# A change to a kernel

A Trainium2 kernel in raw Bass. Each change is traced through the code before it is run; then its result is given, and at the end why.

## The inputs

From the reference program:

~~~python
D_MODEL = 1024
BATCH = 1
SEQ = 128
DEPTH = 2
DEC_BATCH = 1
DEC_SEQ = 256
PAST_LEN = 128
GRID_W = 64
N_EVEN = (DEPTH + 1) // 2
N_ODD = DEPTH // 2
NORM_EPS = 1e-6
ROPE_BASE = 10000.0
HA = 4
DKA = 128
DVA = 128
GLA_CHUNK = 16
HB = 4
DKB = 128
DVB = 128
MLSTM_CHUNK = 64
HQ_C = 8
HKV_C = 2
G_C = HQ_C // HKV_C
HD_C = 64
WINDOW = 128
BAND_BLOCK = 128
H_D = 8
D_CQ = 384
D_C = 256
NOPE = 64
ROPE = 32
VD = 64
Q_BLOCK = 128
D_FF = -(-8 * D_MODEL // (3 * 256)) * 256
MIX_EVEN = HA * DVA + HB * DVB
MIX_ODD = HQ_C * HD_C + H_D * VD
EVEN_SPLITS = (HA * DKA, HA * DKA, HA * DKA, HA * DVA, HA * DVA, HB * DKB, HB * DKB, HB * DVB, HB * DVB, 4 * HB)
ODD_SPLITS = (HQ_C * HD_C, HKV_C * HD_C, HKV_C * HD_C, D_CQ, D_C, ROPE)
P_EVEN = sum(EVEN_SPLITS)
P_ODD = sum(ODD_SPLITS)
F32 = jnp.float32
kernel_name = 'hybrid_diffusion_prefix_trunk_step'
~~~

The reference program's inputs, by name, type and shape:

~~~text
x_prompt: float32 [1, 128, 1024]
x_sample: float32 [1, 256, 1024]
state_hgrn: float32 [1, 1, 2, 4, 128, 128]
state_mlstm_c: float32 [1, 1, 2, 4, 128, 128]
state_mlstm_n: float32 [1, 1, 2, 4, 128]
state_mlstm_m: float32 [1, 1, 2, 4]
cache_swa_k: float32 [1, 1, 128, 2, 64]
cache_swa_v: float32 [1, 1, 128, 2, 64]
cache_mla_ckv: float32 [1, 1, 128, 256]
cache_mla_krope: float32 [1, 1, 128, 32]
c: float32 [1, 1024]
c_ctx: float32 [1024]
w_in_even: float32 [1, 1024, 4624]
hgrn_lower_bounds: float32 [2, 2, 512]
hgrn_norm_g: float32 [1, 128]
mlstm_gate_bias: float32 [1, 4, 4]
mlstm_norm_g: float32 [1, 128]
w_out_even: float32 [1, 1024, 1024]
w_in_odd: float32 [1, 1024, 1440]
swa_sink: float32 [1, 8]
mla_q_norm_g: float32 [1, 384]
mla_w_uq: float32 [1, 384, 768]
mla_kv_norm_g: float32 [1, 256]
mla_w_uk: float32 [1, 256, 512]
mla_w_uv: float32 [1, 256, 512]
w_out_odd: float32 [1, 1024, 1024]
ada_w: float32 [2, 1024, 6144]
ada_b: float32 [2, 6144]
norm1_g: float32 [2, 1024]
norm2_g: float32 [2, 1024]
ffn_w1: float32 [2, 1024, 2816]
ffn_w3: float32 [2, 1024, 2816]
ffn_w2: float32 [2, 2816, 1024]
final_norm_g: float32 [1024]
~~~

## The kernel

This version passes the check below. Parts that the changes do not touch are left out, as marked.

~~~python
from contextlib import ExitStack
import numpy as np
import concourse.bass as bass
from concourse import mybir
F32 = mybir.dt.float32
F32R = mybir.dt.float32r
I32 = mybir.dt.int32
ALU = mybir.AluOpType
ACT = mybir.ActivationFunctionType
AX = mybir.AxisListType
P = 128
D = 1024
DT = D // P
# ... lines 14 to 18 left out
FF = 2816
FT = FF // P
# ... lines 21 to 27 left out
ROWS = {}
# ... lines 29 to 43 left out
NCONST = _n
def shape_constants():
# ... lines 46 to 52 left out
    rows, cols = (pos // 64).astype(np.float32), (pos % 64).astype(np.float32)
# ... lines 54 to 58 left out
        for a, at in ((0, rows), (1, cols)):
# ... lines 60 to 79 left out
    rep = np.zeros((P, P), np.float32)
# ... lines 81 to 108 stand in the diff
    RAW, SPLIT = 3, 2
    number = {(n, i): u for u, (n, i, _, _) in enumerate(units)}
    native = [n.startswith("ada") for n, _, _, _ in units]
    split_units = [u for u in range(len(units)) if not native[u]]
    split_index = {u: s for s, u in enumerate(split_units)}
    native_index = {u: s for s, u in enumerate(u for u in range(len(units)) if native[u])}
    ctx = ExitStack()
    with ctx:
        def sb(name, shape, dt=F32):
            return ctx.enter_context(nc.sbuf_tensor(name, shape, dt))
# ... lines 119 to 124 left out
        w_hi = [sb(f"w_hi{i}", [P, 2048], F32R) for i in range(SPLIT)]
        w_lo = [sb(f"w_lo{i}", [P, 2048], F32R) for i in range(SPLIT)]
        const = sb("const", [P, NCONST])
# ... lines 128 to 134 stand in the diff
        oml = sb("oml", [P, 8])
        lbt = sb("lbt", [P, 3, 8])
        row_in = sb("row_in", [1, 32])
# ... lines 138 to 150 left out
        (q, PF, SI, kf, kb, SF, PX, Qd, Kd, Am, S0, C0, va, vb, ga, qm, km) = overlay(
            [(n, HB, F32) for n in ("q", "PF", "SI", "kf", "kb", "SF", "PX", "Qd", "Kd")]
            + [("Am", [P, NCH, H, P], F32), ("S0", [P, 2, H, P], F32), ("C0", [P, 2, H, P], F32), ("va", [P, NCH, 512], F32), ("vb", [P, NCH, 512], F32)]
            + [(n, HB, F32) for n in ("ga", "qm", "km")])
# ... lines 155 to 171 left out
        ob = kb
        S1 = flat(q)[:, 0:1024].rearrange("p (d h v) -> p d h v", d=2, h=H)
        Sout = flat(PX)[:, 0:1024].rearrange("p (d h v) -> p d h v", d=2, h=H)
        o_hg = SF
        hm = PX
# ... lines 177 to 196 left out
        class Ring:
            def __init__(self, name, banks):
                self.name, self.banks, self.n, self.at = name, banks, len(banks), {}
                self.done = sem(name + "_filled")
                self.free = [sem(f"{name}{b}_read") for b in banks]
            def fill(self, pe, key):
                m = self.at[key] = len(self.at)
                if m >= self.n:
                    pe.wait_ge(self.free[m % self.n], m // self.n)
                return bank[self.banks[m % self.n]]
            def filled(self, eng, key):
                eng.wait_ge(self.done, self.at[key] + 1)
                return bank[self.banks[self.at[key] % self.n]]
            def read(self, key):
# ... lines 211 to 217 stand in the diff
        S = {}
# ... lines 219 to 234 left out
        release = {}
# ... lines 236 to 249 left out
        marks = {}
        def mark(mm, key):
            marks[key] = len(marks) + 1
            mm.then_inc(S["half_used"], 1)
        jobs, job_tile = [], []
        for kind, base in (("swa", 0), ("mla", 4)):
# ... lines 256 to 264 left out
                for n in range(len(jobs))]
# ... lines 266 to 271 stand in the diff
        @block.tensor
        def _(pe):
            def raw_unit(u):
                pe.wait_ge(raw_in[u % RAW], raw_need[u])
                return raw[u % RAW][:, 0:2048].rearrange("p (k n) -> p k n", k=DT)
            def weight(u, kt, k, c, n=P):
                at = units[u][3] * k + c
# ... lines 279 to 300 left out
            def tokens(key, u, c, n, chunk, k_tiles=DT, x=(h_hi, h_lo), out=None, more=False, last=True):
# ... lines 302 to 309 left out
                for j, (s_hi, s_lo, m_hi, m_lo) in enumerate(terms):
                    pe.matmul(bk[:, at:at + n], s_hi, m_hi, start=j == 0, stop=False)
                    pe.matmul(bk[:, at:at + n], s_hi, m_lo, start=False, stop=False)
                    mm = pe.matmul(bk[:, at:at + n], s_lo, m_hi, start=False, stop=j == k_tiles - 1)
                if last:
                    mm.then_inc(dense.done, 1)
                    release[u] = (dense.done, dense.at[key] + 1)
                return bk
            def turn(ring, key, parts):
                bk = ring.fill(pe, key)
                for at, src in parts:
# ... lines 321 to 342 stand in the diff
                    pe.wait_ge(S["stat_read"], n)
                pe.matmul(bank[4][:, 0:T], ones, sq[:, m % 2, :], start=m == 0, stop=m == DT - 1)\
# ... lines 345 to 351 left out
            def ffn(l, ready, n):
                for f in range(FT):
# ... lines 354 to 360 stand in the diff
                        u = number[(f"down{l}", 2 * m + half)]
                        unit_ready(u)
                        for k in range(11):
                            f = 11 * half + k
                            if m == 0:
                                pe.wait_ge(S["u_ready"], FT * l + f + 1)
                            mm = three(out, [(*weight(u, 11, k, 0), u_hi[:, f, :], u_lo[:, f, :])],
# ... lines 368 to 383 left out
            pe.matmul(out[:, 0:32], ones[0:1, :], row_in[:, :], start=True, stop=True).then_inc(misc.done, 1)
            pe.wait_ge(S["x_in"], 32)
            for c in range(NCH):
                for g in range(2):
# ... lines 388 to 396 stand in the diff
            def level(i):
                pe.wait_ge(S["level_ready"], i + 1)
                for c in range(NCH):
                    out = misc.fill(pe, ("level", i, c))
                    for h in range(H):
                        mm = pe.matmul(out[:, h * P:(h + 1) * P], Kd[:, h, c * P:(c + 1) * P],
# ... lines 403 to 414 left out
            bk = None
# ... lines 416 to 422 stand in the diff
            for i, c in enumerate((0, 0, 1, 2)):
                misc.was_read(pe, ("kfin", i))
                out = misc.fill(pe, ("kv", i))
                for h in range(H):
                    mm = pe.matmul(out[:, h * P:(h + 1) * P], kt4[i][:, h * P:(h + 1) * P],
# ... lines 428 to 433 stand in the diff
                if c == 1:
# ... lines 435 to 438 left out
                for h in range(H):
# ... lines 440 to 442 left out
                    if c:
                        terms.append(((S0 if c == 1 else S1)[:, 0, h, :], Qd[:, h, t]))
                        terms.append(((S1 if c == 1 else S0)[:, 1, h, :], Kd[:, h, t]))
                    for a, (s, m) in enumerate(terms):
# ... lines 447 to 458 stand in the diff
            for d, tri, order in ((0, tri_f, (0, 1, 2)), (1, tri_b, (0, 2, 1))):
                for i, c in enumerate(order):
                    o = out[:, (c * 2 + d) * 4:(c * 2 + d) * 4 + 4]
                    start = d == 0 and c == 0
                    if i == 2:
# ... lines 464 to 469 stand in the diff
            turn(misc, "k_tok", [(h * P, km[:, h, 0:P]) for h in range(H)])
            for h in range(H):
                bk = dense.fill(pe, ("qk", h))
                blocks = [(0, 0), (1, 1), (1, 2), (2, 2)]
                for i, (s, t) in enumerate(blocks):
                    mm = pe.matmul(bk[:, i * P:(i + 1) * P], km[:, h, s * P:(s + 1) * P], qm[:, h, t * P:(t + 1) * P],
                                   start=i == 0, stop=i == 3, skip_group_check=True)
                mm.then_inc(dense.done, 1)
                bk = dense.fill(pe, ("qk10", h))
                pe.matmul(bk[:, 0:P], km[:, h, 2 * P:3 * P], qm[:, h, P:2 * P], start=True, stop=True)\
                    .then_inc(dense.done, 1)
                for d in range(2):
                    j = 2 * h + d
# ... lines 483 to 488 stand in the diff
                    M = rows[:, d, :]
# ... lines 490 to 508 left out
                    for key, lhs, st in ((("num", j), lambda c: vb[:, c, h * P:(h + 1) * P], C0[:, d, h, :]),
# ... lines 510 to 514 left out
                        if d == 0:
                            pe.matmul(bk[:, P:T], lhs(1), a[:, P:T], start=False, stop=False, skip_group_check=True)
                            mm = pe.matmul(bk[:, 2 * P:T], lhs(2), a[:, T:512], start=False, stop=True,
                                           skip_group_check=True)
                        else:
                            pe.matmul(bk[:, P:2 * P], lhs(1), a[:, P:2 * P], start=False, stop=False,
                                      skip_group_check=True)
                            pe.matmul(bk[:, 2 * P:T], lhs(2), a[:, 2 * P:T], start=False, stop=False,
                                      skip_group_check=True)
# ... lines 524 to 529 stand in the diff
                              skip_group_check=True)
# ... lines 531 to 540 stand in the diff
            features(("kc",), in1(2), 0)
# ... lines 542 to 549 left out
            def norm_of(key, k_tiles, n0):
                out = misc.fill(pe, key)
                for k in range(k_tiles):
                    pe.wait_ge(S["cq_sq"], n0 + k + 1)
                    mm = pe.matmul(out[:, 0:T], ones, sq[:, k % 2, :], start=k == 0, stop=k == k_tiles - 1)
                    if k < k_tiles - 1:
                        mark(mm, (key, k))
# ... lines 557 to 562 stand in the diff
                pe.matmul(out[:, 0:TL], matrix, src, start=True, stop=True).then_inc(misc.done, 1)
# ... lines 564 to 635 left out
            def values(n, job):
                kind, heads, t, k0, nk = job
                misc.was_read(pe, ("pT", n))
                first, last = ends[n]
                if first:
                    pv_bank[0] = pvs.fill(pe, ("pv", job_tile[n]))
                for i, h in enumerate(heads):
                    b = h % 2 * 64
                    at = pv_at(n, h)
                    for k in range(nk // P):
                        chunk = k0 // P + k
                        v = (vt[:, chunk, h // 4 * 64:h // 4 * 64 + 64] if kind == "swa"
                             else vm[:, chunk, h * 64:h * 64 + 64])
                        mm = pe.matmul(pv_bank[0][b:b + 64, at:at + P], v,
                                       pT[:, n % 2, (i * nk + k * P):(i * nk + (k + 1) * P)],
                                       start=k == 0 and (i, at) in starts[n], stop=k == nk // P - 1,
                                       skip_group_check=True)
                if last:
                    mm.then_inc(pvs.done, 1)
                else:
                    mark(mm, ("pv", n))
            pv_bank = [None]
            pe_own = [0]
            for n in range(len(jobs) + 2):
                if n < len(jobs):
                    scores(n, jobs[n])
                if 1 <= n <= len(jobs):
# ... lines 663 to 672 stand in the diff
                turn(misc, ("y", m), [(c * P, ht[:, m % 2, c * P:(c + 1) * P]) for c in range(NCH)])
# ... lines 674 to 722 left out
        def _(act):
# ... lines 724 to 729 left out
            def split_to(end):
                while split_at[0] < min(end, len(split_units)):
                    s = split_at[0]
                    u = split_units[s]
                    n = units[u][2] * units[u][3]
                    act.wait_ge(raw_in[u % RAW], raw_need[u])
                    if s >= SPLIT:
                        act.wait_ge(*release[split_units[s - SPLIT]])
                    act.activation(w_hi[s % SPLIT][:, 0:n], raw[u % RAW][:, 0:n], ACT.Copy)\
                        .then_inc(S["hi_ready"], 1)
                    split_at[0] += 1
# ... lines 741 to 743 left out
            def end_of(name, n):
                return split_index[number[(name, n - 1)]] + 1
            def evacuate(ring, key, dst, src, func=ACT.Copy, **kw):
                bk = ring.filled(act, key)
                act.activation(dst, src(bk), func, **kw).then_inc(ring.read(key), 1)
            def square(src, i, sig="sq_ready"):
                act.activation(sq[:, i % 2, :], src, ACT.Square).then_inc(S[sig], 1)
            def norm(n, base, high=True):
                act.wait_ge(S["stat_done"], 8 * (n + 1))
                act.activation(rstd[:, 0, :], bank[4][:, 0:T], ACT.Ln, bias=eps_col[:, :], scale=1.0 / D)\
# ... lines 754 to 759 stand in the diff
                        act.activation(h_hi[:, m, :], ht[:, m % 2, :], ACT.Copy).then_inc(S["hhi_ready"], 1)
# ... lines 761 to 770 left out
            def ffn(l, n):
                end = end_of(f"up{l}", FT)
                for f in range(FT):
                    ahead(f"up{l}", f, end)
                    bk = dense.filled(act, ("gate", l, f))
                    if f >= 2:
                        dense.was_read(act, ("up", l, f - 2))
                    act.activation(sa[:, f % 2, :], bk[:, 0:T], ACT.Silu).then_inc(dense.read(("gate", l, f)), 1)
# ... lines 779 to 785 stand in the diff
            for name, (at, k) in ROWS.items():
                a = I[name]
                src = {1: lambda: a.rearrange("(r e) -> r e", e=P),
# ... lines 789 to 791 left out
                act.dma_start(vec_rows[at:at + k, :], src).then_inc(S["rows_in"], 16)
# ... lines 793 to 810 left out
            act.activation(cond[:, :, 1], col("c_ctx"), ACT.Silu).then_inc(S["cond_ready"], 1)
# ... lines 812 to 816 left out
            for m in range(DT):
# ... lines 818 to 824 stand in the diff
                h = j % 4
                dst, f = ((q, ACT.Silu), (PF, ACT.Sigmoid), (SI, ACT.Sigmoid))[j // 4]
                act.activation(dst[:, h, :], bk[:, 0:T], f).then_inc(dense.read(("in0", j)), 1)
            for j in range(6, 18):
# ... lines 829 to 835 left out
                else:
                    for i in (2 * j, 2 * j + 1):
# ... lines 838 to 843 stand in the diff
            for i in range(2):
                bk = misc.filled(act, ("kv", i))
                act.activation(Sout[:, i, :, :], bk[:, :].rearrange("p (h v) -> p h v", h=H), ACT.Copy)\
                    .then_inc(misc.read(("kv", i)), 1)
            misc.was_read(act, ("kv", 1))
            act.dma_start(O[2].rearrange("b n d h k v -> k (b n d) h v"), Sout).then_inc(S["s_out"], 16)
            def mixer_out(kind, src, n0, base):
                for h in range(H + 1):
                    if h < H:
                        if h >= 2:
                            misc.filled(act, (kind, h - 2))
                        square(src[:, h, :], h, "mo_sq")
                    if h:
                        g = h - 1
                        bk = misc.filled(act, (kind, g))
                        if n0 + g >= 2:
                            act.wait_ge(S["mo_t"], n0 + g - 1)
                        act.activation(rstd[:, g % 2, :], bk[:, 0:T], ACT.Ln, bias=eps_col[:, :], scale=1.0 / P)\
                            .then_inc(misc.read((kind, g)), 1)
                        misc.was_read(act, (kind, g))
                        act.activation(rstd[:, g % 2, :], rstd[:, g % 2, :], ACT.Exp, scale=-0.5)\
                            .then_inc(S["mo_rstd"], 1)
                        act.wait_ge(S["ht_ready"], base + g + 1)
                        act.activation(h_hi[:, base - 8 + g, :], ht[:, g % 2, :], ACT.Copy)\
                            .then_inc(S["hhi_ready"], 1)
# ... lines 869 to 880 left out
            step(act.activation(rows[:, 2:4, :], rows[:, 2:4, :], ACT.Exp, scale=-1.0))
# ... lines 882 to 888 stand in the diff
                evacuate(dense, ("qk", h), QK[:, 0:512], lambda b: b[:, :])
# ... lines 890 to 923 left out
            for dst, src in cache:
# ... lines 925 to 931 stand in the diff
            ahead("in1", 2, end)
# ... lines 933 to 982 left out
            act.activation(out_r[:], bk[:, 3 * P:3 * P + 32], ACT.Copy).then_inc(misc.read(("ctx_cache",)), 1)
            misc.was_read(act, ("ctx_cache",))
            act.dma_start(O[6].rearrange("b n t h e -> (b n t) (h e)"), out_k[:]).then_inc(S["odd_sent"], 16)
# ... lines 986 to 991 stand in the diff
                    scale = 64 ** -0.5 if kind == "swa" else 96 ** -0.5
# ... lines 993 to 1003 left out
                if 1 <= n <= len(jobs):
                    kind, heads, t, k0, nk = jobs[n - 1]
                    w = len(heads) * nk
                    if n >= 3:
                        if ("pv", n - 3) in marks:
                            act.wait_ge(S["half_used"], marks[("pv", n - 3)])
# ... lines 1010 to 1012 left out
                if n >= 2 and ends[n - 2][1]:
# ... lines 1014 to 1020 stand in the diff
            ffn(1, 4)
            norm(4, 0, high=False)
# ... lines 1023 to 1031 left out
        def _(dve):
            own = [0]
            col = lambda name, i=None: (vec[:, ROWS[name][0]:ROWS[name][0] + ROWS[name][1]] if i is None
                                        else vec[:, ROWS[name][0] + i:ROWS[name][0] + i + 1])
            def step(ins):
# ... lines 1037 to 1054 stand in the diff
                g = vec[:, ROWS[f"norm{n % 2 + 1}_g"][0] + 8 * l:][:, 0:8]
                step(dve.tensor_tensor(gain[:, n], gain[:, n], g.unsqueeze(2).to_broadcast([P, 8, 2]), ALU.mult))
            def low(m, base):
# ... lines 1058 to 1064 stand in the diff
                for m in range(DT):
                    if m >= 2:
                        dve.wait_ge(S["h_ready"], base + m - 1)
                    step(dve.tensor_tensor(ht[:, m % 2, :], X[:, m, :], rstd[:, 0, :], ALU.mult))
                    for c, a, b in ((1, 0, TC), (0, TC, T)):
                        ins = dve.tensor_scalar(ht[:, m % 2, a:b], ht[:, m % 2, a:b], gain[:, n, m, c:c + 1],
                                                mod[:, l, 8 * k + m, c:c + 1], ALU.mult, ALU.add)
# ... lines 1072 to 1077 stand in the diff
                for c, a, b in ((1, 0, TC), (0, TC, T)):
                    ins = dve.scalar_tensor_tensor(X[:, m, a:b], bk[:, a:b], mod[:, l, 8 * k + m, c:c + 1],
                                                   X[:, m, a:b], ALU.mult, ALU.add)
                ins.then_inc(dense.read(key), 1)
            def ffn(l):
                def low_u(f):
                    dve.wait_ge(S["uhi_ready"], FT * l + f + 1)
                    dve.tensor_tensor(u_lo[:, f, :], uf[:, f % 2, :], u_hi[:, f, :].bitcast(F32), ALU.subtract)\
                        .then_inc(S["u_ready"], 1)
                for f in range(FT):
                    dense.was_read(dve, ("gate", l, f))
                    bk = dense.filled(dve, ("up", l, f))
                    if f >= 2:
                        dve.wait_ge(S["u_ready"], FT * l + f - 1)
                    dve.tensor_tensor(uf[:, f % 2, :], sa[:, f % 2, :], bk[:, 0:T], ALU.mult)\
                        .then_inc(dense.read(("up", l, f)), 1)
# ... lines 1094 to 1100 stand in the diff
            own[0] += 1
            bk = misc.filled(dve, "vec")
            dve.tensor_copy(vec[:, :], bk[:, 0:NROWS]).then_inc(misc.read("vec"), 1)
            bk = misc.filled(dve, "ada_b")
            dve.tensor_copy(ada_b_col[:, :], bk[:, 0:96]).then_inc(misc.read("ada_b"), 1)
            bk = misc.filled(dve, "rowb")
            dve.tensor_copy(rowb[:, :], bk[:, 0:32]).then_inc(misc.read("rowb"), 1)
            misc.was_read(dve, "rowb")
            step(dve.tensor_scalar(neg_sink[:, :], rowb[:, 0:8], -1.0, None, ALU.mult))
            for c in range(NCH):
                for g in range(2):
                    bk = dense.filled(dve, ("x", c, g))
                    dve.tensor_copy(X[:, 4 * g:4 * g + 4, c * P:(c + 1) * P],
                                    bk[:, :].rearrange("p (j t) -> p j t", j=4)).then_inc(dense.read(("x", c, g)), 1)
# ... lines 1115 to 1119 left out
            step(dve.tensor_tensor(lbt[:, 2, :], lbt[:, 0, :], lbt[:, 1, :], ALU.add))
# ... lines 1121 to 1128 stand in the diff
                    dense.was_read(dve, ("in0", 4 + j))
                    step(dve.tensor_scalar(f[:, h, :], f[:, h, :], oml[:, j:j + 1], lb[:, j:j + 1], ALU.mult, ALU.add))
# ... lines 1131 to 1134 left out
            for i, L in enumerate(LEVELS):
# ... lines 1136 to 1166 left out
                for c in range(NCH):
# ... lines 1168 to 1173 left out
                    else:
                        dve.copy_predicated(Am[:, c], mask.bitcast(I32), b3).then_inc(misc.read(("level", i, c)), 1)
# ... lines 1176 to 1178 left out
                .then_inc(S["kfin_ready"], 1)
# ... lines 1180 to 1186 stand in the diff
                for h in range(H):
                    ins = dve.scalar_tensor_tensor(S1[:, d, h, :], S0[:, d, h, :], tot(h), bk[:, h * P:(h + 1) * P],
# ... lines 1189 to 1194 stand in the diff
                .then_inc(dense.read("gates"), 1)
            dense.was_read(dve, "gates")
            for c in range(NCH):
                bk = dense.filled(dve, ("hg_o", c))
# ... lines 1199 to 1206 stand in the diff
                    dve.scalar_tensor_tensor(ht[:, h % 2, :], src[:, h, :], g, gate[:, h, :], ALU.mult, ALU.mult)\
                        .then_inc(S["ht_ready"], 1)
# ... lines 1209 to 1215 stand in the diff
            dve.wait_ge(S["gates_abs"], 1)
            dve.tensor_tensor(LF, LF, LE, ALU.subtract).then_inc(S["gates_log"], 1)
            bk = misc.filled(dve, "B")
# ... lines 1219 to 1224 stand in the diff
                    .then_inc(misc.read(("rows", c)), 1)
                misc.was_read(dve, ("rows", c))
            sh = 1
            while sh < TL:
                f, g = rows[:, 0, :], rows[:, 1, :]
                step(dve.tensor_copy(row_copy, f))
                for lo, hi in ((0, P), (P, T)):
                    if sh < hi - lo:
# ... lines 1233 to 1238 stand in the diff
            for d in range(2):
# ... lines 1240 to 1245 left out
            for h in range(H):
                for d in range(2):
# ... lines 1248 to 1262 left out
                    dve.tensor_tensor(qs, qm[:, h, P:T], bk[:, 0:TL], ALU.mult).then_inc(misc.read(("ss", j)), 1)
# ... lines 1264 to 1266 left out
                        misc.was_read(dve, "k_tok")
# ... lines 1268 to 1273 stand in the diff
                    step(dve.reciprocal(den, den))
                    bk = misc.filled(dve, ("num", j))
                    dst = hm[:, h, :] if d == 0 else hf
                    dve.tensor_tensor(dst, bk[:, 0:T], den, ALU.mult).then_inc(misc.read(("num", j)), 1)
                    misc.was_read(dve, ("num", j))
                    if d == 0:
                        dve.engine_nop().then_inc(S["h_done"], 1)
# ... lines 1281 to 1297 stand in the diff
                src = cqf[:, k, :] if i == 0 else ckvf[:, k - 3, :]
                g = col("mla_q_norm_g", k) if i == 0 else col("mla_kv_norm_g", k - 3)
                dve.scalar_tensor_tensor(src, src, g, rstd[:, i, :], ALU.mult, ALU.mult).then_inc(S["cq_t"], 1)
# ... lines 1301 to 1329 left out
            for n in range(len(jobs) + 2):
# ... lines 1331 to 1359 left out
                if n >= 2 and ends[n - 2][1]:
                    tile = job_tile[n - 2]
                    dve.wait_ge(S["pv_hi"], list(dict.fromkeys(job_tile)).index(tile) + 1)
# ... lines 1363 to 1373 stand in the diff
            dve.wait_ge(S["rstd_ready"], 5)
            for m in range(DT):
# ... lines 1376 to 1386 left out
def kernel(**inputs):
# ... lines 1388 to 1391 left out
    for name in _INS + ["shape_constants"]:
        a = np.ascontiguousarray(inputs[name] if name in inputs else shape_constants())
        arrays[f"in_{name}"] = a
        I[name] = nc.dram_tensor(f"in_{name}", a.shape, mybir.dt.from_np(a.dtype), kind="ExternalInput").ap()
    for i, shape in enumerate(_OUTS):
        O.append(nc.dram_tensor(f"out_{i}", shape, F32, kind="ExternalOutput").ap())
# ... lines 1398 to 1400 left out
~~~

## The check

Each version is built for the chip and then run in the instruction-level simulator with its race detector on. The run must end, and the outputs must be finite and agree with the reference within bounds. A version can fail by a data race, a semaphore race, a deadlock, NaN or inf, wrong values, a read of memory that it has not written, or a refusal by the build. The simulator fills memory that was never written with NaN and refuses most reads of bytes that still belong to an earlier tile. The race detector takes semaphore waits and drains, with what follows from them, as order. Queue order serves between TensorE's matmuls and transposes, except in the row-tile case below; on another engine it does not order a compute instruction's write after an earlier compute instruction's read, whatever the distance. It also counts as data races, when nothing orders them, two engines on one PSUM bank and 32-partition quadrant, reads included; two matmuls from different row tiles of one tiling mode into one bank and quadrant; and two Pool instructions in which different Q7 cores both read or both write the same 16 partitions, the cores being counted from each operand's start partition. A wait on an engine's compute instruction covers its earlier compute instructions. Most reads of SBUF or PSUM bytes last written under another tensor's name are refused, padding included.

## Change 1, to the kernel above

~~~diff
--- before.py
+++ after.py
@@ -81,28 +81,49 @@
     rep[96:] = np.tile(np.eye(32, dtype=np.float32), (1, 4))
     put("rep", rep)
     return out
+ADA_PLACES = {"start": 4, "norm0": 1, "hgrn_end": 2, "states": 2, "hgrn_norm": 2, "gates": 3, "mlstm": 3,
+              "mlstm_norm": 1, "norm1": 1, "norm2": 1, "projections": 1, "attention": 2, "norm3": 1}
+assert sum(ADA_PLACES.values()) == 24
+def ada_pairs(place):
+    at = 0
+    for name, n in ADA_PLACES.items():
+        if name == place:
+            return range(at, at + n)
+        at += n
+    raise KeyError(place)
 def plan_units():
     units = []
-    add = lambda name, n, kt, cols: units.extend((name, i, kt, cols) for i in range(n))
-    for l in range(2):
-        ada = lambda a, b: units.extend((f"ada{l}", i, DT, 256) for i in range(4 * a, 4 * b))
-        ada(0, 2)
-        if l == 0:
-            add("in0", 18, DT, 256)
-            units.append(("gates", 0, DT, 16))
-            ada(2, 5)
-            add("out0", 4, DT, 256)
-        else:
-            add("in1", 5, DT, 256)
-            units.append(("in1", 5, DT, 160))
-            add("uq", 2, 3, 384)
-            add("uk", 2, 2, 256)
-            add("uv", 2, 2, 256)
-            ada(2, 5)
-            add("out1", 4, DT, 256)
-        add(f"up{l}", FT, DT, 256)
-        ada(5, 6)
-        add(f"down{l}", 16, 11, 128)
+    add = lambda name, n, kt, cols, first=0: units.extend((name, first + i, kt, cols) for i in range(n))
+    def ada(place):
+        units.extend((f"ada{p // 12}", 2 * (p % 12) + i, DT, 256) for p in ada_pairs(place) for i in range(2))
+    ada("start")
+    add("in0", 2, DT, 256)
+    ada("norm0")
+    add("in0", 16, DT, 256, 2)
+    add("gates", 1, DT, 16)
+    add("out0", 2, DT, 256)
+    for place in ("hgrn_end", "states", "hgrn_norm", "gates", "mlstm", "mlstm_norm"):
+        ada(place)
+    add("out0", 2, DT, 256, 2)
+    add("up0", 2, DT, 256)
+    ada("norm1")
+    add("up0", FT - 2, DT, 256, 2)
+    add("down0", 16, 11, 128)
+    add("in1", 2, DT, 256)
+    ada("norm2")
+    add("in1", 3, DT, 256, 2)
+    add("in1", 1, DT, 160, 5)
+    add("uq", 2, 3, 384)
+    ada("projections")
+    add("uk", 2, 2, 256)
+    add("uv", 2, 2, 256)
+    add("out1", 2, DT, 256)
+    ada("attention")
+    add("out1", 2, DT, 256, 2)
+    add("up1", 2, DT, 256)
+    ada("norm3")
+    add("up1", FT - 2, DT, 256, 2)
+    add("down1", 16, 11, 128)
     return units
 def build(nc, I, O):
     units = plan_units()
@@ -128,7 +149,7 @@
         vec = sb("vec", [P, NROWS])
         ada_b_col = sb("ada_b_col", [P, 96])
         cond = sb("cond", [P, DT, 2])
-        ada_row = sb("ada_row", [2, 1024])
+        ada_row = sb("ada_row", [2, 2, 512])
         mod = sb("mod", [P, 2, 48, 2])
         gain = sb("gain", [P, 4, DT, 2])
         lb = sb("lb", [P, 8])
@@ -211,7 +232,8 @@
                 return self.free[self.at[key] % self.n]
             def was_read(self, eng, key):
                 eng.wait_ge(self.read(key), self.at[key] // self.n + 1)
-        dense = Ring("dense", [0, 1, 2, 3])
+        dense = Ring("dense", [0, 1, 2])
+        adas = Ring("ada", [3])
         misc = Ring("misc", [5, 6, 7])
         pvs = Ring("pv", [4])
         STAT = bank[4]
@@ -266,6 +288,8 @@
         def pv_at(n, h):
             kind, heads, t, _, _ = jobs[n]
             return (h - heads[0]) // 2 * P if t == 0 else (t - 1) * P
+        at_jobs = [4 * (i + 1) for i in range(len(ada_pairs("attention")))]
+        fill_after = {n: [p] for n, p in zip(at_jobs, ada_pairs("attention"))}
         starts = []
         for n, (kind, heads, t, _, _) in enumerate(jobs):
             starts.append({(i, 0) for i in range(2)} if t == 0 else ({(0, 0)} if t == 1 else set()))
@@ -321,22 +345,26 @@
                     rows, cols = src.shape
                     tr = pe.transpose(bk[0:cols, at:at + rows], src, const[0:rows, 0:rows])
                 tr.then_inc(ring.done, 1)
-            def modulation(l, first, end):
-                for i in range(first, end):
-                    u = number[(f"ada{l}", i)]
-                    w = raw_unit(u)
-                    out = misc.fill(pe, ("ada", l, i))
-                    for k in range(DT):
-                        mm = pe.matmul(out[0:2, 0:256], cond[:, k, :], w[:, k, :], start=k == 0, stop=k == DT - 1)
-                    mm.then_inc(misc.done, 1)
-                    release[u] = (misc.done, misc.at[("ada", l, i)] + 1)
-                    if i % 4 == 3:
-                        g = i // 4
-                        out = misc.fill(pe, ("mod", l, g))
-                        misc.was_read(pe, ("ada", l, i))
+            def modulation(place, pairs=None):
+                for p in (ada_pairs(place) if pairs is None else pairs):
+                    out = adas.fill(pe, ("ada", p))
+                    for i in range(2):
+                        u = number[(f"ada{p // 12}", 2 * (p % 12) + i)]
+                        w = raw_unit(u)
+                        for k in range(DT):
+                            mm = pe.matmul(out[0:2, 256 * i:256 * i + 256], cond[:, k, :], w[:, k, :],
+                                           start=i == 0 and k == 0, stop=k == DT - 1, skip_group_check=True)
+                        if i == 0:
+                            mark(mm, ("ada", p))
+                            release[u] = (S["half_used"], marks[("ada", p)])
+                    mm.then_inc(adas.done, 1)
+                    release[u] = (adas.done, adas.at[("ada", p)] + 1)
+                    if p % 2:
+                        out = adas.fill(pe, ("mod", p // 2))
                         for j in range(8):
-                            tr = pe.transpose(out[:, 2 * j:2 * j + 2], ada_row[:, j * P:(j + 1) * P], const[0:2, 0:2])
-                        tr.then_inc(misc.done, 1)
+                            tr = pe.transpose(out[:, 2 * j:2 * j + 2],
+                                              ada_row[:, j // 4, j % 4 * P:j % 4 * P + P], const[0:2, 0:2])
+                        tr.then_inc(adas.done, 1)
             def stat(n, m):
                 pe.wait_ge(S["sq_ready"], 8 * n + m + 1)
                 if m == 0 and n:
@@ -354,7 +382,6 @@
                     u = number[(f"up{l}", f)]
                     features(("gate", l, f), u, 0, ready=ready if f == 0 else None)
                     features(("up", l, f), u, P)
-                modulation(l, 20, 24)
                 for m in range(DT):
                     out = dense.fill(pe, ("down", l, m))[:, 0:T]
                     for half in range(2):
@@ -388,9 +415,11 @@
                     turn(dense, ("x", c, g), [(j * P, xtok[:, c, (4 * g + j) * P:(4 * g + j + 1) * P])
                                               for j in range(4)])
             pe.wait_ge(S["cond_ready"], 1)
-            modulation(0, 0, 8)
+            modulation("start", range(0, 2))
             for m in range(DT):
                 stat(0, m)
+            modulation("start", range(2, 4))
+            modulation("norm0")
             in0 = lambda c: (number[("in0", c // 256)], c % 256)
             for j in range(12):
                 features(("in0", j), *in0(j * P), ready=0 if j == 0 else None)
@@ -416,7 +445,7 @@
             for c in range(NCH):
                 bk = tokens("gates", number[("gates", 0)], 0, 16, c, out=None if c == 0 else (bk, 16 * c),
                             last=c == NCH - 1)
-            modulation(0, 8, 20)
+            modulation("hgrn_end")
             pe.wait_ge(S["kfin_ready"], 2)
             for i, (src, c) in enumerate(((SF, 0), (PX, 0), (SF, 1), (PX, 2))):
                 turn(misc, ("kfin", i), [(h * P, src[:, h, c * P:(c + 1) * P]) for h in range(H)])
@@ -428,6 +457,7 @@
                                    va[:, c, h * P:(h + 1) * P], start=h == 0, stop=h == H - 1,
                                    skip_group_check=True)
                 mm.then_inc(misc.done, 1)
+            modulation("states")
             for c in range(NCH):
                 misc.was_read(pe, ("level", len(LEVELS) - 1, c))
             for c in range(NCH):
@@ -447,12 +477,15 @@
                         mm = pe.matmul(o, s, m, start=h == 0 and a == 0, stop=h == H - 1 and a == len(terms) - 1,
                                        skip_group_check=True)
                 mm.then_inc(dense.done, 1)
-            def mix_norm(kind, n0):
+            def mix_norm(kind, n0, place):
+                pairs = ada_pairs(place)
                 for h in range(H):
+                    if h % 2 == 0:
+                        modulation(place, pairs[h // 2:h // 2 + 1])
                     pe.wait_ge(S["mo_sq"], n0 + h + 1)
                     out = misc.fill(pe, (kind, h))
                     pe.matmul(out[:, 0:T], ones, sq[:, h % 2, :], start=True, stop=True).then_inc(misc.done, 1)
-            mix_norm("hg_norm", 0)
+            mix_norm("hg_norm", 0, "hgrn_norm")
             tri_f, tri_b = cst("tri_f"), cst("tri_b")
             pe.wait_ge(S["gates_log"], 1)
             out = misc.fill(pe, "B")
@@ -464,6 +497,7 @@
                         pe.matmul(o, ones, LF[:, order[1], d, :], start=False, stop=False, skip_group_check=True)
                     mm = pe.matmul(o, tri, LF[:, c, d, :], start=start, stop=True, skip_group_check=True)
             mm.then_inc(misc.done, 1)
+            modulation("gates", ada_pairs("gates")[0:1])
             misc.was_read(pe, "B")
             for c in range(NCH):
                 turn(misc, ("rows", c), [(k * P, GB[:, c, k, :]) for k in range(4)])
@@ -483,6 +517,7 @@
                     sel = ident[0:4, h:h + 1].to_broadcast([4, P])
                     big = cst("big_f" if d == 0 else "big_b")
                     if j == 0:
+                        modulation("gates", ada_pairs("gates")[1:])
                         pe.wait_ge(S["rows_done"], 2)
                         pe.wait_ge(S["c0_in"], 16)
                     bk = dense.fill(pe, ("M", j))
@@ -524,6 +559,8 @@
                             mm = pe.matmul(bk[:, P:2 * P], lhs(2), a[:, T:512], start=False, stop=True,
                                            skip_group_check=True)
                         mm.then_inc(misc.done if key[0] == "num" else dense.done, 1)
+                    if d:
+                        modulation("mlstm", ada_pairs("mlstm")[h:h + 1])
                     pe.wait_ge(S["k_in_ready"], j + 1)
                     bk = misc.fill(pe, ("C", j))
                     pe.matmul(bk[:, 0:P], k_in[:, j % 2, :], vb[:, 0, h * P:(h + 1) * P], start=True, stop=True,
@@ -531,10 +568,11 @@
                     at = 127 if d == 0 else 0
                     pe.matmul(bk[0:1, P:2 * P], Ew[:, j % 2, at:at + 1], k_tok[:, h * P:(h + 1) * P],
                               start=False, stop=True, skip_group_check=True).then_inc(misc.done, 1)
-            mix_norm("ml_norm", 4)
+            mix_norm("ml_norm", 4, "mlstm_norm")
             out_projection(0, 8, 1)
+            modulation("norm1")
             ffn(0, 16, 2)
-            modulation(1, 0, 8)
+            modulation("norm2")
             in1 = lambda i: number[("in1", i)]
             for j in range(4):
                 features(("qc", j), in1(j // 2), j % 2 * P, ready=24 if j == 0 else None)
@@ -557,6 +595,7 @@
                 mm.then_inc(misc.done, 1)
             norm_of("cq_norm", 3, 0)
             norm_of("ckv_norm", 2, 3)
+            modulation("projections")
             turn_s, turn_m = cst("swa_turn"), cst("mla_turn")
             def rotate(key, matrix, src):
                 out = misc.fill(pe, key)
@@ -663,10 +702,12 @@
                     turned(n - 1, jobs[n - 1])
                 if n >= 2:
                     values(n - 2, jobs[n - 2])
-            modulation(1, 8, 20)
+                if n in fill_after:
+                    modulation("attention", fill_after[n])
             for tile in dict.fromkeys(job_tile):
                 pvs.was_read(pe, ("pv", tile))
             out_projection(1, None, 3)
+            modulation("norm3")
             ffn(1, 32, 4)
             for m in range(DT):
                 pe.wait_ge(S["y_ready"], m + 1)
@@ -754,6 +795,8 @@
                     .then_inc(S["stat_read"], 1)
                 act.wait_ge(S["stat_read"], n + 1)
                 act.activation(rstd[:, 0, :], rstd[:, 0, :], ACT.Exp, scale=-0.5).then_inc(S["rstd_ready"], 1)
+                if n == 0:
+                    split_to(SPLIT)
                 if high:
                     for m in range(DT):
                         act.wait_ge(S["ht_ready"], base + m + 1)
@@ -779,7 +822,7 @@
                     dense.was_read(act, ("up", l, f))
                     act.activation(u_hi[:, f, :], uf[:, f % 2, :], ACT.Copy).then_inc(S["uhi_ready"], 1)
                 for m in range(DT):
-                    split_to(min(split_index[number[(f"down{l}", 2 * m + 1)]] + SPLIT, end_of(f"down{l}", 16)))
+                    split_to(split_index[number[(f"down{l}", 2 * m + 1)]] + SPLIT)
                     dense.was_read(act, ("down", l, m))
                     squares(n, m)
             act.dma_start(const[:, 0:256], I["shape_constants"][:, 0:256]).then_inc(S["const_in"], 16)
@@ -818,7 +861,6 @@
                 squares(0, m)
             norm(0, 0)
             end = end_of("gates", 1)
-            split_to(SPLIT)
             for j in range(12):
                 ahead("in0", j // 2, end)
                 bk = dense.filled(act, ("in0", j))
@@ -838,6 +880,7 @@
                         dst, f, sc = {4: (ga, ACT.Silu, 1.0), 5: (qm, ACT.Copy, P ** -0.5), 6: (km, ACT.Copy, 1.0),
                                       8: (ob, ACT.Sigmoid, 1.0)}[i // 4]
                         evacuate(dense, ("in0", i), dst[:, i % 4, :], lambda b: b[:, 0:T], f, scale=sc)
+            split_to(split_index[number[("out0", 0)]] + SPLIT)
             act.wait_ge(S["qi_ready"], 2)
             for i in range(4):
                 evacuate(misc, ("kfin", i), kt4[i], lambda b: b[:, :])
@@ -882,7 +925,6 @@
             for d in range(2):
                 act.activation(ss_row[:, d, :], rows[:, d, P:T], ACT.Exp, scale=-1.0, bias=m0_col[:, d:d + 1])\
                     .then_inc(S["rows_done"], 1)
-            split_to(split_index[number[("out0", 0)]] + SPLIT)
             for h in range(H):
                 if h:
                     act.wait_ge(S["A_ready"], 2 * h)
@@ -925,7 +967,6 @@
                 act.dma_start(dst, src).then_inc(S["cache_in"], 16)
             norm(2, 24)
             end = end_of("uv", 2)
-            split_to(split_index[number[("in1", 0)]] + SPLIT)
             for j in range(4):
                 ahead("in1", j // 2, end)
                 evacuate(dense, ("qc", j), qc[:, j, :], lambda b: b[:, 0:T])
@@ -986,6 +1027,7 @@
             act.dma_start(O[7].rearrange("b n t h e -> (b n t) (h e)"), vt[:, 0, :]).then_inc(S["odd_sent"], 16)
             act.dma_start(O[8].rearrange("b n t e -> (b n t) e"), out_c[:]).then_inc(S["odd_sent"], 16)
             act.dma_start(O[9].rearrange("b n t e -> (b n t) e"), out_r[:]).then_inc(S["odd_sent"], 16)
+            split_to(split_index[number[("out1", 0)]] + SPLIT)
             for n in range(len(jobs) + 2):
                 if n < len(jobs):
                     kind, heads, t, k0, nk = jobs[n]
@@ -1014,7 +1056,6 @@
                     tile = job_tile[n - 2]
                     bk = pvs.filled(act, ("pv", tile))
                     act.activation(mix_part(h_hi, tile), mix_bank(bk, tile), ACT.Copy).then_inc(S["pv_hi"], 1)
-            split_to(split_index[number[("out1", 0)]] + SPLIT)
             out_projection(1, 3)
             norm(3, 32)
             act.wait_ge(S["odd_sent"], 64)
@@ -1037,18 +1078,17 @@
                 own[0] += 1
                 ins.then_inc(S["dve_own"], 1)
                 dve.wait_ge(S["dve_own"], own[0])
-            def modulation(l, first, end):
-                for i in range(first, end):
-                    bk = misc.filled(dve, ("ada", l, i))
-                    dve.tensor_copy(ada_row[:, i % 4 * 256:i % 4 * 256 + 256], bk[0:2, 0:256])\
-                        .then_inc(misc.read(("ada", l, i)), 1)
-                    if i % 4 == 3:
-                        g = i // 4
-                        bk = misc.filled(dve, ("mod", l, g))
+            def modulation(place, pairs=None):
+                for p in (ada_pairs(place) if pairs is None else pairs):
+                    bk = adas.filled(dve, ("ada", p))
+                    dve.tensor_copy(ada_row[:, p % 2, :], bk[0:2, :]).then_inc(adas.read(("ada", p)), 1)
+                    if p % 2:
+                        l, g = p // 12, p % 12 // 2
+                        bk = adas.filled(dve, ("mod", p // 2))
                         dve.tensor_tensor(mod[:, l, 8 * g:8 * g + 8, :], bk[:, 0:16].rearrange("p (j c) -> p j c", c=2),
                                           ada_b_col[:, 48 * l + 8 * g:48 * l + 8 * g + 8].unsqueeze(2)
-                                          .to_broadcast([P, 8, 2]), ALU.add).then_inc(misc.read(("mod", l, g)), 1)
-                        misc.was_read(dve, ("mod", l, g))
+                                          .to_broadcast([P, 8, 2]), ALU.add).then_inc(adas.read(("mod", p // 2)), 1)
+                        adas.was_read(dve, ("mod", p // 2))
             def gains(n):
                 l, k = n // 2, 1 + 3 * (n % 2)
                 step(dve.tensor_scalar(gain[:, n], mod[:, l, 8 * k:8 * k + 8, :], 1.0, None, ALU.add))
@@ -1058,7 +1098,7 @@
                 dve.wait_ge(S["hhi_ready"], base + m + 1)
                 dve.tensor_tensor(h_lo[:, m, :], ht[:, m % 2, :], h_hi[:, m, :].bitcast(F32), ALU.subtract)\
                     .then_inc(S["h_ready"], 1)
-            def norm(n, base):
+            def norm(n, base, place):
                 l, k = n // 2, 3 * (n % 2)
                 gains(n)
                 dve.wait_ge(S["rstd_ready"], n + 1)
@@ -1072,6 +1112,7 @@
                     ins.then_inc(S["ht_ready"], 1)
                     if m:
                         low(m - 1, base)
+                    modulation(place, ada_pairs(place)[m:m + 1])
                 low(DT - 1, base)
             def residual(key, l, m, k):
                 bk = dense.filled(dve, key)
@@ -1094,7 +1135,6 @@
                     if f:
                         low_u(f - 1)
                 low_u(FT - 1)
-                modulation(l, 20, 24)
                 for m in range(DT):
                     residual(("down", l, m), l, m, 5)
             dve.memset(eps_col[:, :], EPS).then_inc(S["dve_own"], 1)
@@ -1121,8 +1161,8 @@
             step(dve.reciprocal(lbt[:, 2, :], lbt[:, 2, :]))
             step(dve.tensor_tensor(lb[:, :], lbt[:, 0, :], lbt[:, 2, :], ALU.mult))
             step(dve.tensor_scalar(oml[:, :], lb[:, :], -1.0, 1.0, ALU.mult, ALU.add))
-            modulation(0, 0, 8)
-            norm(0, 0)
+            modulation("start")
+            norm(0, 0, "norm0")
             for d, (f, k) in enumerate(((PF, kf), (SI, kb))):
                 for h in range(H):
                     j = 4 * d + h
@@ -1180,7 +1220,7 @@
             for o, f in ((Qd, PF), (Kd, SI)):
                 dve.tensor_tensor(o[:, :, P:T], q[:, :, P:T], f[:, :, P:T], ALU.mult).then_inc(S["qi_ready"], 1)
             dve.wait_ge(S["qi_ready"], 2)
-            modulation(0, 8, 20)
+            modulation("hgrn_end")
             dve.wait_ge(S["state_in"], 16)
             for d, tot in ((0, lambda h: PF[:, h, 2 * P - 1:2 * P]), (1, lambda h: SI[:, h, 2 * P:2 * P + 1])):
                 bk = misc.filled(dve, ("kv", 2 + d))
@@ -1189,6 +1229,7 @@
                                                    ALU.mult, ALU.add)
                 ins.then_inc(misc.read(("kv", 2 + d)), 1)
             misc.was_read(dve, ("kv", 3))
+            modulation("states")
             bk = dense.filled(dve, "gates")
             dve.tensor_tensor(G, bk[:, 0:48].rearrange("p (c j) -> p c j", c=NCH),
                               rowb[:, 8:24].unsqueeze(1).to_broadcast([P, NCH, 16]), ALU.add)\
@@ -1199,8 +1240,11 @@
                 dve.tensor_copy(o_hg[:, :, c * P:(c + 1) * P], bk[:, :].rearrange("p (h t) -> p h t", h=H))\
                     .then_inc(dense.read(("hg_o", c)), 1)
                 dense.was_read(dve, ("hg_o", c))
-            def mixer_out(src, gate, g, n0, base):
+            def mixer_out(src, gate, g, n0, base, place):
+                pairs = ada_pairs(place)
                 for h in range(H):
+                    if h % 2 == 0:
+                        modulation(place, pairs[h // 2:h // 2 + 1])
                     dve.wait_ge(S["mo_rstd"], n0 + h + 1)
                     dve.tensor_tensor(src[:, h, :], src[:, h, :], rstd[:, h % 2, :], ALU.mult).then_inc(S["mo_t"], 1)
                     dve.wait_ge(S["mo_t"], n0 + h + 1)
@@ -1209,7 +1253,7 @@
                     dve.wait_ge(S["hhi_ready"], base + h + 1)
                     dve.tensor_tensor(h_lo[:, base - 8 + h, :], ht[:, h % 2, :],
                                       h_hi[:, base - 8 + h, :].bitcast(F32), ALU.subtract).then_inc(S["h_ready"], 1)
-            mixer_out(o_hg, ga, col("hgrn_norm_g"), 0, 8)
+            mixer_out(o_hg, ga, col("hgrn_norm_g"), 0, 8, "hgrn_norm")
             G5 = G.rearrange("p c (d k h) -> p c d k h", d=2, k=2)
             dve.engine_nop().then_inc(S["gates_ready"], 1)
             step(dve.tensor_scalar(LF, G5[:, :, :, 1, :], 0.0, None, ALU.min))
@@ -1219,6 +1263,7 @@
             B4 = bk[:, 0:24].rearrange("p (c d h) -> p c d h", c=NCH, d=2)
             dve.tensor_copy(GB[:, :, 2:4, :], B4)
             dve.tensor_tensor(GB[:, :, 0:2, :], G5[:, :, :, 0, :], B4, ALU.subtract).then_inc(misc.read("B"), 1)
+            modulation("gates", ada_pairs("gates")[0:1])
             for c in range(NCH):
                 bk = misc.filled(dve, ("rows", c))
                 dve.tensor_copy(rows[:, :, c * P:(c + 1) * P], bk[0:4, :].rearrange("p (k t) -> p k t", k=4))\
@@ -1233,6 +1278,8 @@
                         dve.tensor_tensor(f[:, lo + sh:hi], f[:, lo + sh:hi], row_copy[:, lo:hi - sh], ALU.max)
                         last = dve.tensor_tensor(g[:, lo:hi - sh], g[:, lo:hi - sh], g[:, lo + sh:hi], ALU.max)
                 step(last)
+                if sh in (8, 64):
+                    modulation("gates", ada_pairs("gates")[1:2] if sh == 8 else ada_pairs("gates")[2:])
                 sh *= 2
             dve.wait_ge(S["small_in"], 64)
             dve.tensor_scalar(rows[:, 0:2, 0:P], rows[:, 0:2, 0:P], 0.0, None, ALU.max)
@@ -1268,6 +1315,8 @@
                     at = 127 if d == 0 else 0
                     dve.tensor_scalar(k_in[:, j % 2, :], k_tok[:, h * P:(h + 1) * P], Ew[:, j % 2, at:at + 1], None,
                                       ALU.mult).then_inc(S["k_in_ready"], 1)
+                    if d:
+                        modulation("mlstm", ada_pairs("mlstm")[h:h + 1])
                     misc.was_read(dve, ("em", j))
                     dense.was_read(dve, ("den", j))
                     step(dve.tensor_tensor(den, den, em, ALU.max))
@@ -1281,17 +1330,17 @@
                     else:
                         dve.tensor_tensor(hm[:, h, :], hm[:, h, :], hf, ALU.add).then_inc(S["h_done"], 1)
             dve.wait_ge(S["h_done"], 8)
-            mixer_out(hm, ob, col("mlstm_norm_g"), 4, 12)
+            mixer_out(hm, ob, col("mlstm_norm_g"), 4, 12, "mlstm_norm")
             for m in range(DT):
                 residual(("out", 0, m), 0, m, 2)
             dense.was_read(dve, ("out", 0, 7))
-            norm(1, 16)
+            norm(1, 16, "norm1")
             dve.wait_ge(S["s_out"], 16)
             dve.wait_ge(S["m_sent"], 16)
             dve.wait_ge(S["c_sent"], 32)
             ffn(0)
-            modulation(1, 0, 8)
-            norm(2, 24)
+            norm(2, 24, "norm2")
+            modulation("projections")
             for k in range(5):
                 i = 0 if k < 3 else 1
                 dve.wait_ge(S["cq_rstd"], i + 1)
@@ -1363,11 +1412,12 @@
                     bk = pvs.filled(dve, ("pv", tile))
                     dve.tensor_tensor(mix_part(h_lo, tile), mix_bank(bk, tile), mix_part(h_hi, tile).bitcast(F32),
                                       ALU.subtract).then_inc(pvs.read(("pv", tile)), 1)
-            modulation(1, 8, 20)
+                if n in fill_after:
+                    modulation("attention", fill_after[n])
             for m in range(DT):
                 residual(("out", 1, m), 1, m, 2)
             dense.was_read(dve, ("out", 1, 7))
-            norm(3, 32)
+            norm(3, 32, "norm3")
             dve.wait_ge(S["odd_sent"], 64)
             ffn(1)
             dense.was_read(dve, ("down", 1, 7))
~~~

### Trace

**1. Hunks in order.**
- `ADA_PLACES`, `plan_units`: the 24 pairs of ada units are spread through the raw stream.
- `ada_row`: [2,1024] becomes [2,2,512].
- Rings: `dense` falls to banks 0-2; new `adas` holds bank 3.
- `fill_after`: pairs after jobs 4 and 8.
- PE `modulation`: two units per bank fill, with a `half_used` mark between them.
- PE calls are moved; `mix_norm` gains `place`.
- ACT: the `split_to` calls for in0, out0, in1 and out1 move or go; the cap in the down loop goes.
- DVE: `modulation`, `norm`, `mixer_out`, the row scan, mlstm and attention receive matching calls.

**2. Pair numbers.** start 0-3, norm0 4, hgrn_end 5-6, states 7-8, hgrn_norm 9-10, gates 11-13, mlstm 14-16, mlstm_norm 17, norm1 18, norm2 19, projections 20, attention 21-22, norm3 23. The total is 24. Old unit i had group i//4. The new units 2(p%12)+i have group p%12//2, the same. Needs: norm 0 reads groups 0 and 1 (pairs 0-3). out0 reads group 2 (pair 5). norm 1 reads groups 3 and 4 (pair 9). down0 reads group 5 (pair 11). norm 2 needs pair 15, out1 pair 17, norm 3 pair 21, down1 pair 23. Each precedes its reader on DVE, and `adas.was_read(dve, ("mod", p // 2))` orders the write of `mod`.

**3. Two halves in bank 3.** The first matmul has `start=i == 0 and k == 0`; the second half starts false in columns 256-511. As the Trainium skill's PSUM page states, `first_mm` clears the whole bank for the quadrant and a later write to a clear column overwrites. So k=0 of the second half overwrites and k=1..7 add. The output of 2x512 fp32 is 2048 bytes, one bank. The values are right.

**4. `ada_row`.** `dve.tensor_copy(ada_row[:, p % 2, :], bk[0:2, :])` increments the read semaphore; the mod fill waits for it, with one slot, so m reads must have come. Pair 2g was read before pair 2g+1 was filled. Overwrite by the next pair: DVE waits on `adas.done` from a matmul issued after the transposes, and matmuls complete in order. The slice `ada_row[:, j // 4, j % 4 * P...]` ends at 512 for j=3 and 7. No race here.

**5. Release by mark.** Can `half_used` be met by another increment? All printed marks are on PE matmuls, numbered in trace order, and each mm takes one increment. The value is exact. Readers use `marks[...]`, traced after PE.

**6. Start of the raw stream, RAW=3.** Units 0-7 start, 8-9 in0, 10-11 norm0. Unit 11 takes slot 2, held by unit 8, which needs a split. PE issues pairs 0-1, all stats, pairs 2-3, then pair 4. ACT computes rstd from the stats and then `if n == 0: split_to(SPLIT)`, before any wait for `ht_ready`. DVE can sit in `modulation` at m=0 of norm 0 meanwhile. Unit 8 needs unit 5 used, which is in pair 2 and waits for nothing from the norm. The chain ends.

**7. hgrn_end.** Units: gates 28, out0 29-30, pair 5 at 31-32. Unit 32 needs out0 0 split, unit 33 out0 1. ACT's new `split_to` sits after the in0 loop; out0 1 waits for the release of gates, posted by PE just before `modulation("hgrn_end")`. ACT then reads kfin. DVE waits for pairs 5-6 before kv 2, and PE supplies them first. This closes. Whether some scratch shares w_hi or w_lo at this earlier time lies in omitted lines; `w_hi` and `w_lo` are printed as separate `sb` tensors.

**8. Three dense banks.** gates, hg_o 0, hg_o 1, hg_o 2: the last now needs gates read. DVE reads gates after states and before hg_o; PE issues states before hg_o. Mlstm gives six fills per head: qk, qk10, M0, den0, M1, den1. den0 waits for qk, M1 for qk10, den1 for M0. Every one is an older key, and `Ring` forms all counts from `self.n`. The ACT reads of qk10 and M are not printed. In ffn, up 1 waits for gate 0, read by ACT at f=0. For attention, scores n may wait for n-1; ACT handles `jobs[n]` in its own iteration, and turned n-2 is issued before scores n. Exact fills are omitted.

**9. Norm and scan interleaves.** In `mix_norm`, PE does pair 9 at h=0 and pair 10 at h=2 before waiting for `mo_sq` 3; DVE does the same at h=0 and h=2 after finishing h=1, whose norm PE has issued. mlstm_norm has one pair; the h=2 slice is empty on both. In the scan sh=8 and sh=64 both occur (sh<256), giving pairs 12 and 13. PE reaches them at j==0 before `rows_done`, needing only rows 0-2, k_tok and the qk fills, whose old banks DVE has read.

**10. mlstm.** DVE waits for pair 14+h after incrementing `k_in_ready`; PE issues the pair before waiting for it. PE reaches this after num and den. num j needs C j-1 read; the lines from `k_in` to num on DVE show no C read between. h=3 has an empty slice on both.

**11. norm1 and norm3.** Units: out0 2-3 at 57-58, up0 0-1 at 59-60, pair 18 at 61-62. Unit 62 needs slot 2, so up0 0 must be split. DVE waits for pair 18 at m=0 of norm 1 and ACT's norm waits for its `ht_ready`. So up0 0 must be split inside `out_projection`, which is omitted. If it splits two units from the current one, at out0 3 it takes up0 0. A cap at the end of out0 would hang. Formerly up0 followed out0 with no ada between, so a cap there was not needed. norm3 has the same shape.

**12. norm2.** down0 15 is 98, in1 0 is 99, pair 19 at 101-102; unit 102 needs unit 99 split. The uncapped `split_to(split_index[...] + SPLIT)` at m=7 takes down 15 and in1 0, whose slot waits for down 14, the first half of m=7. This closes, and shows that the two-unit window was counted.

**13. projections, attention.** Unit 110 needs uq 0 (107) split, reached by `ahead` at in1 5 with the same window. DVE waits for pair 20 before `cq_t`; PE has both norms first. Whether ACT's ckv squares wait on `cq_t` is omitted. Attention: out1 0-1 are split before the loop, so 117-120 can load; PE and DVE both stop at n=4 and 8, after values n-2. At down1's end `min(end, len(split_units))` bounds the split.

**14. Weighing.** No printed line shows a race or wrong value. The riskiest point is pair 18 behind up0 0, then pair 20; a fault there would be a deadlock. The printed window in the down loop suggests that both close. The riskiest new access, the `ada_row` rewrite, is closed by `adas.filled`. The forecast is a pass.

Verdict before the run: it passes the check (chance of passing: 72 in 100).

### Result

The version passed the check.

## Why change 1 passed

A near version deadlocked:

~~~text
DeadlockException: Deadlock detected!
simulate(): machine quiescent with 73 timeline(s) still parked — deadlock:
  core 0 I-208: parked on SemWait { wait: SyncWait { sync_type: semaphore, id: 114, ant_name: Some("raw_in2"), wait_mode: sem_ge_imm, wait_value: Some(64), wait_reg: None }, receive_overhead_ns: 29 }
  core 0 I-7378: parked on SemWait { wait: SyncWait { sync_type: semaphore, id: 116, ant_name: Some("lo_ready"), wait_mode: sem_ge_imm, wait_value: Some(1), wait_reg: None }, receive_overhead_ns: 0 }
[cut]
~~~

From that version to this one:

~~~diff
--- before.py
+++ after.py
@@ -796,4 +796,6 @@
                 act.wait_ge(S["stat_read"], n + 1)
                 act.activation(rstd[:, 0, :], rstd[:, 0, :], ACT.Exp, scale=-0.5).then_inc(S["rstd_ready"], 1)
+                if n == 0:
+                    split_to(SPLIT)
                 if high:
                     for m in range(DT):
@@ -821,5 +823,5 @@
                     act.activation(u_hi[:, f, :], uf[:, f % 2, :], ACT.Copy).then_inc(S["uhi_ready"], 1)
                 for m in range(DT):
-                    split_to(min(split_index[number[(f"down{l}", 2 * m + 1)]] + SPLIT, end_of(f"down{l}", 16)))
+                    split_to(split_index[number[(f"down{l}", 2 * m + 1)]] + SPLIT)
                     dense.was_read(act, ("down", l, m))
                     squares(n, m)
@@ -860,5 +862,4 @@
             norm(0, 0)
             end = end_of("gates", 1)
-            split_to(SPLIT)
             for j in range(12):
                 ahead("in0", j // 2, end)
@@ -967,5 +968,4 @@
             norm(2, 24)
             end = end_of("uv", 2)
-            split_to(split_index[number[("in1", 0)]] + SPLIT)
             for j in range(4):
                 ahead("in1", j // 2, end)
~~~

The change could most easily have broken where an ada unit stands in the raw stream behind a unit that must first be split. Pair 4 is units 10 and 11. With `RAW` 3, unit 11 takes the slot of unit 8, which is `("in0", 0)` and needs its split.

DVE stops in `modulation(place, ada_pairs(place)[m:m + 1])` at m=0 of norm 0, so `ht_ready` does not go past 1. ACT's loop waits for 2 at m=1. The line under `if n == 0:` calls `split_to(SPLIT)` before that loop, so both units are split first. Units 8 and 9 need only units 5 and 6, which PE uses without the norm's result.

In the near version the split came after `norm(0, 0)`. The message fits. `raw_in2` at 64 is the fourth load of slot 2 (units 2, 5, 8, 11) at 16 each. `lo_ready` at 1 means that no unit had been split. The two parked instructions are likely PE at unit 11 and the load that must reuse its slot.

Removing the cap guards the same pattern at unit 102, which needs unit 99 split: the down loop now splits unit 99 before `norm(2, 24)`. The call after that norm came too late for this and is gone. No run shows that second hang. The rule comes from the code.

On a chip. No chip run of this version is shown, and a pass in the simulator leaves that open.

The trace in hindsight. The forecast was right. Step 6 decided it: unit 11 needs unit 8 split, and the split precedes "any wait for `ht_ready`". Step 12 found the same pattern at units 99 and 102, and its recount holds: at m=7 the window takes down 15 and in1 0. Steps 8, 10, 11 and 13 rested partly on left-out lines: other fills and reads, `out_projection`, `ahead`, and the ckv squares. Step 14 leaned on a guess that the down loop's window speaks for the others. The pass settles those doubts for the simulator: pair 18 behind up0 0, pair 20 behind uq 0, and the three-bank `dense` ring do not hang.

To carry over. When units that need no split are interleaved in a shared ring of raw slots, find for each the unit whose slot it reuses, and check that the engine splitting that unit does so before any wait that depends on the new unit.
